# Last main expert slot: the down-projection moves from the two-bank O unit to banks T0 and T1, with matching waits in the result copy and the scatter

A Trainium2 kernel in raw Bass, reviewed for correctness before it was run.

## The reference

~~~python
import math
import jax, jax.numpy as jnp
from jax import lax
import numpy as np
D_MODEL = 1024
BATCH = 1
SEQ = 512
DEPTH = 2
DEC_BATCH = 8
DEC_SEQ = 8
PAST_LEN = 256
PAGE_SIZE = 128
D_MIX = D_MODEL
D_A = D_MIX // 2
H_A = 8
DH_A = D_A // H_A
CHUNK = 128
D_B = D_MIX - D_A
H_B = 4
DV = D_B // H_B
DK = DV // 2
D_QK = H_B * 2 * DK
D_IN = 2 * D_A + 2 * D_QK + D_B
Q_BLOCK = 128
ATTN_SCALE = DK ** -0.5
NEG_INF = -1e30
N_GROUPS = 4
E_PER = 4
N_EXP = N_GROUPS * E_PER
TOP_K = 2
D_E = 256
EPS = 1e-6
kernel_name = "hymba_chunkmlp_diffattn_hmoe_step"
def rmsnorm(x, g):
    xf = x.astype(jnp.float32)
    y = xf * lax.rsqrt(jnp.mean(xf * xf, axis=-1, keepdims=True) + EPS)
    return y.astype(x.dtype) * g
def in_proj(x, g1, w_in, av_g, qn_g, kn_g):
    b, t, _ = x.shape
    z = rmsnorm(x, g1) @ w_in
    a = jax.nn.gelu(z[..., :2 * D_A])
    u = a[..., :D_A]
    va = rmsnorm(a[..., D_A:], av_g)
    q = z[..., 2 * D_A:2 * D_A + D_QK].reshape(b, t, H_B, 2, DK)
    k = z[..., 2 * D_A + D_QK:2 * D_A + 2 * D_QK].reshape(b, t, H_B, 2, DK)
    vb = z[..., 2 * D_A + 2 * D_QK:].reshape(b, t, H_B, DV)
    return u, va, rmsnorm(q, qn_g), rmsnorm(k, kn_g), vb
def masked_ws(ws):
    tril = jnp.tril(jnp.ones((CHUNK, CHUNK), dtype=bool))
    return jnp.where(tril[None], ws, jnp.zeros_like(ws))
def chunk_mix_prompt(va, ws_m, bs):
    b, t, _ = va.shape
    vc = va.reshape(b, t // CHUNK, CHUNK, H_A, DH_A)
    s = jnp.einsum('hts,bcshd->bcthd', ws_m, vc) + bs.T[None, None, :, :, None]
    return s.reshape(b, t, D_A)
def chunk_mix_sample(va, ws_m, bs):
    b, n, _ = va.shape
    vs = va.reshape(b, n, H_A, DH_A)
    s = jnp.einsum('hts,bshd->bthd', ws_m[:, :n, :n], vs) + bs[:, :n].T[None, :, :, None]
    return s.reshape(b, n, D_A)
def diff_lambda(lq1, lk1, lq2, lk2, lam_init):
    f = jnp.float32
    return (jnp.exp(jnp.sum(lq1.astype(f) * lk1.astype(f))) -
            jnp.exp(jnp.sum(lq2.astype(f) * lk2.astype(f))) + lam_init)
def diff_core(q, k, v, mask, lam):
    s = jnp.einsum('bqhmd,bkhmd->bhmqk', q, k).astype(jnp.float32) * ATTN_SCALE
    s = jnp.where(mask[None, None, None], s, NEG_INF)
    p = jax.nn.softmax(s, axis=-1)
    a = p[:, :, 0] - lam * p[:, :, 1]
    return jnp.einsum('bhqk,bkhd->bqhd', a.astype(v.dtype), v)
def attn_prompt(q, k, v, lam):
    b, t = q.shape[:2]
    kpos = jnp.arange(t)
    def blk(i):
        qs = lax.dynamic_slice_in_dim(q, i * Q_BLOCK, Q_BLOCK, axis=1)
        qpos = i * Q_BLOCK + jnp.arange(Q_BLOCK)
        return diff_core(qs, k, v, kpos[None, :] <= qpos[:, None], lam)
    o = lax.map(blk, jnp.arange(t // Q_BLOCK))
    return jnp.moveaxis(o, 0, 1).reshape(b, t, H_B, DV)
def attn_sample(q, k_new, v_new, k_past, v_past, lam):
    n = q.shape[1]
    past = k_past.shape[1]
    k_all = jnp.concatenate([k_past, k_new], axis=1)
    v_all = jnp.concatenate([v_past, v_new], axis=1)
    mask = jnp.concatenate([jnp.ones((n, past), dtype=bool),
                            jnp.tril(jnp.ones((n, n), dtype=bool))], axis=1)
    return diff_core(q, k_all, v_all, mask, lam)
def merge_out(u, s_a, o_b, on_g, lam_init, w_out):
    b, t, _ = u.shape
    a_out = u * s_a
    b_out = (rmsnorm(o_b, on_g) * (1.0 - lam_init)).reshape(b, t, D_B)
    return jnp.concatenate([a_out, b_out], axis=-1) @ w_out
def hier_moe(x, g2, r_g, r_e, w_gate, w_up, w_down):
    b, t, d = x.shape
    h = rmsnorm(x, g2).reshape(b * t, d)
    pg = jax.nn.softmax((h @ r_g).astype(jnp.float32), axis=-1)
    gi = jnp.argmax(pg, axis=-1)
    gw = jnp.max(pg, axis=-1)
    le = (h @ r_e).astype(jnp.float32).reshape(-1, N_GROUPS, E_PER)
    le_sel = jnp.take_along_axis(le, gi[:, None, None], axis=1)[:, 0]
    tw, ti = lax.top_k(jax.nn.softmax(le_sel, axis=-1), TOP_K)
    tw = tw / jnp.sum(tw, axis=-1, keepdims=True)
    eidx = gi[:, None] * E_PER + ti
    gates = jnp.sum(jax.nn.one_hot(eidx, N_EXP, dtype=jnp.float32) * (gw[:, None] * tw)[..., None], axis=1)
    hg = jnp.einsum('nd,edf->nef', h, w_gate)
    hu = jnp.einsum('nd,edf->nef', h, w_up)
    a = jax.nn.silu(hg) * hu * gates.astype(h.dtype)[..., None]
    return jnp.einsum('nef,efd->nd', a, w_down).reshape(b, t, d)
def setup_inputs(seed: int = 0) -> dict:
    key = jax.random.key(seed)
    ks = jax.random.split(key, 26)
    n_pages = PAST_LEN // PAGE_SIZE
    n_used = DEC_BATCH * n_pages
    n_pool = n_used + n_used // 4
    f = jnp.float32
    nrm = lambda k, shape, s: jax.random.normal(k, shape, f) * s
    gain = lambda k, shape: 1.0 + 0.02 * jax.random.normal(k, shape, f)
    page_table = jax.random.permutation(ks[4], n_pool)[:n_used].reshape(DEC_BATCH, n_pages).astype(jnp.int32)
    return {
        "x_prompt": nrm(ks[0], (BATCH, SEQ, D_MODEL), 1.0),
        "x_sample": nrm(ks[1], (DEC_BATCH, DEC_SEQ, D_MODEL), 1.0),
        "cache_k": nrm(ks[2], (DEPTH, n_pool, PAGE_SIZE, H_B, 2 * DK), 1.0),
        "cache_v": nrm(ks[3], (DEPTH, n_pool, PAGE_SIZE, H_B, DV), 1.0),
        "page_table": page_table,
        "norm1_g": gain(ks[5], (DEPTH, D_MODEL)),
        "w_in": nrm(ks[6], (DEPTH, D_MODEL, D_IN), D_MODEL ** -0.5),
        "a_vnorm_g": gain(ks[7], (DEPTH, D_A)),
        "a_ws": nrm(ks[8], (DEPTH, H_A, CHUNK, CHUNK), CHUNK ** -0.5),
        "a_bs": 1.0 + nrm(ks[9], (DEPTH, H_A, CHUNK), 0.02),
        "qn_g": gain(ks[10], (DEPTH, DK)),
        "kn_g": gain(ks[11], (DEPTH, DK)),
        "lam_q1": nrm(ks[12], (DEPTH, DK), 0.1),
        "lam_k1": nrm(ks[13], (DEPTH, DK), 0.1),
        "lam_q2": nrm(ks[14], (DEPTH, DK), 0.1),
        "lam_k2": nrm(ks[15], (DEPTH, DK), 0.1),
        "b_onorm_g": gain(ks[16], (DEPTH, DV)),
        "w_out": nrm(ks[17], (DEPTH, D_MIX, D_MODEL), D_MIX ** -0.5),
        "norm2_g": gain(ks[18], (DEPTH, D_MODEL)),
        "router_g": nrm(ks[19], (DEPTH, D_MODEL, N_GROUPS), D_MODEL ** -0.5),
        "router_e": nrm(ks[20], (DEPTH, D_MODEL, N_EXP), D_MODEL ** -0.5),
        "w_gate": nrm(ks[21], (DEPTH, N_EXP, D_MODEL, D_E), D_MODEL ** -0.5),
        "w_up": nrm(ks[22], (DEPTH, N_EXP, D_MODEL, D_E), D_MODEL ** -0.5),
        "w_down": nrm(ks[23], (DEPTH, N_EXP, D_E, D_MODEL), D_E ** -0.5),
    }
def reference(x_prompt, x_sample, cache_k, cache_v, page_table, norm1_g, w_in, a_vnorm_g, a_ws, a_bs,
              qn_g, kn_g, lam_q1, lam_k1, lam_q2, lam_k2, b_onorm_g, w_out, norm2_g,
              router_g, router_e, w_gate, w_up, w_down):
    xp, xs = x_prompt, x_sample
    db, n_new = xs.shape[:2]
    past_len = page_table.shape[1] * cache_k.shape[2]
    kp_rows, vp_rows, ks_rows, vs_rows, cv_rows = [], [], [], [], []
    for l in range(DEPTH):
        lam_init = 0.8 - 0.6 * math.exp(-0.3 * l)
        lam = diff_lambda(lam_q1[l], lam_k1[l], lam_q2[l], lam_k2[l], lam_init)
        ws_m = masked_ws(a_ws[l])
        u, va, q, k, vb = in_proj(xp, norm1_g[l], w_in[l], a_vnorm_g[l], qn_g[l], kn_g[l])
        s_a = chunk_mix_prompt(va, ws_m, a_bs[l])
        o_b = attn_prompt(q, k, vb, lam)
        xp = xp + merge_out(u, s_a, o_b, b_onorm_g[l], lam_init, w_out[l])
        xp = xp + hier_moe(xp, norm2_g[l], router_g[l], router_e[l], w_gate[l], w_up[l], w_down[l])
        kp_rows.append(k.reshape(k.shape[0], k.shape[1], H_B, 2 * DK))
        vp_rows.append(vb)
        u, va, q, k, vb = in_proj(xs, norm1_g[l], w_in[l], a_vnorm_g[l], qn_g[l], kn_g[l])
        s_a = chunk_mix_sample(va, ws_m, a_bs[l])
        k_past = cache_k[l][page_table].reshape(db, past_len, H_B, 2, DK)
        v_past = cache_v[l][page_table].reshape(db, past_len, H_B, DV)
        o_b = attn_sample(q, k, vb, k_past, v_past, lam)
        xs = xs + merge_out(u, s_a, o_b, b_onorm_g[l], lam_init, w_out[l])
        xs = xs + hier_moe(xs, norm2_g[l], router_g[l], router_e[l], w_gate[l], w_up[l], w_down[l])
        ks_rows.append(k.reshape(db, n_new, H_B, 2 * DK))
        vs_rows.append(vb)
        cv_rows.append(va)
    k_prompt = jnp.stack(kp_rows)
    v_prompt = jnp.stack(vp_rows)
    k_sample = jnp.stack(ks_rows)
    v_sample = jnp.stack(vs_rows)
    chunk_v_sample = jnp.stack(cv_rows)
    return (xp, xs, k_prompt, v_prompt, k_sample, v_sample, chunk_v_sample)
_drawn_inputs = setup_inputs
def setup_inputs(seed=0):
    import zlib
    import numpy as np
    out = dict(_drawn_inputs(seed))
    spreads = {}
    factors = {'a_vnorm_g': 8.108, 'a_bs': 9.624, 'b_onorm_g': 2.966, 'norm2_g': 4.162}
    for name, (base, spread) in spreads.items():
        noise = np.random.default_rng([zlib.crc32(name.encode()), seed]).standard_normal(out[name].shape)
        drawn = base * np.exp(spread * noise) if base else spread * noise
        out[name] = __import__('jax').numpy.asarray(drawn.astype(out[name].dtype))
    for name, factor in factors.items():
        out[name] = (out[name] * factor).astype(out[name].dtype)
    return out
~~~

## The kernel before

This version passed the check below.

Parts that the change does not touch are left out, as marked.

~~~python
import math
from contextlib import ExitStack, contextmanager
import numpy as np
import concourse.bass as bass
from concourse import mybir
ALU = mybir.AluOpType
ACT = mybir.ActivationFunctionType
AX = mybir.AxisListType
F32 = mybir.dt.float32
BF16 = mybir.dt.bfloat16
P = 128
L = 2
D = 1024
KD = D // P
NT = 5
TP = 4
TOK = NT * P
PLACE = (0, 1, 2, 4, 3)
SEQ = (0, 1, 2, TP, TP - 1)
LOW, HIGH = slice(0, P // 2), slice(P // 2, P)
NB, NS = 8, 8
NROW = NB * NS
H = 4
DK, DV = 64, 128
HA, DHA = 8, 64
PAGES = 2
NPOOL = 20
E, G, EG = 16, 4, 4
DE = 256
NR = G + E
EPS = 1e-6
SCALE = DK ** -0.5
W = 512
HALF = KD // 2
PIECE = HALF * W
RING = 6
N_IN = 10
N_OUT = 4
N_DENSE = N_IN + N_OUT
PER_EXPERT = 3
BUFFERS = RING + 4
W_LAYER = N_DENSE + E * PER_EXPERT
EXTRA = 12
PER_LAYER = W_LAYER + EXTRA * PER_EXPERT
SKIP = 65536.0
CREDIT = 8
_PAR = [("g2", KD), ("qn", 1), ("on", 1), ("keep", 1), ("init", 1), ("kn", DK), ("av", W),
        ("lam", 4 * DK), ("bs", 4 * P), ("router", KD * 20)]
PAR = {}
# ... lines 50 to 53 left out
NPAR = _at
C_ID, C_CAUSAL, C_BATCH, C_SPREAD, C_FIRST = (slice(i * P, (i + 1) * P) for i in range(5))
NC32 = 8 * P + 64 + NT * 4 + 32 + E * E + 3 * E
C_TRI = slice(5 * P, 7 * P)
C_IOTA = slice(7 * P, 8 * P + 64)
C_ROWS = slice(8 * P + 64, 8 * P + 64 + NT * 4)
C_SLOTS = slice(C_ROWS.stop, C_ROWS.stop + 32)
C_CLASS = slice(C_SLOTS.stop, C_SLOTS.stop + E * E)
C_TIE, C_BASE, C_CAP = (slice(C_CLASS.stop + i * E, C_CLASS.stop + (i + 1) * E) for i in range(3))
C_MAP0, C_MAP1 = slice(4 * P + 16, 4 * P + 17), slice(4 * P + 17, 4 * P + 18)
B_ID, B_CAUSAL = slice(0, P), slice(P, 2 * P)
PAIRS = NB // 2
STILL = 3
CLASSES = [[0], [1], [2], [e for e in range(STILL, E) if e % EG != EG - 1], [e for e in range(E) if e % EG == EG - 1]]
FIRST_PLACE = [0, 1, 2, STILL, E - G]
SLOTS = [[(0, 0, 128)], [(1, 0, 128)], [(2, 0, 128)], [(3, 0, 128)], [(7, 0, 96), (3, P, 32)], [(4, 0, 128)], [(9, 0, 64), (10, 0, 64)], [(5, 0, 128)],
         [(6, 0, 128)], [(11, 0, 64), (15, 0, 64)], [(8, 0, 96), (12, P, 32)], [(12, 0, 128)], [(13, 0, 128)], [(14, 0, 128)]]
NSLOT = len(SLOTS)
B_SAMPLE = slice(2 * P, 2 * P + PAIRS * P)
B_ONES, B_BEFORE, B_FOLD = (slice((2 + PAIRS + i) * P, (3 + PAIRS + i) * P) for i in range(3))
NC16 = (5 + PAIRS) * P
class Count:
# ... lines 76 to 98 left out
    def at(self, *label, less=0):
        local, names = (self.answers or self).where.get((Count.layer, *label), (1 + less, ()))
        return self.sem, self.value(local - less + (self.begin if self.answers else 0), names)
    def now(self, more=0):
        return self.value(self.local + more, [n for n, _, _ in Count.loops])
TURNS = {"extra": EXTRA // 2 - 1}
# ... lines 105 to 151 left out
def program(nc, totals, d):
    Count.loops, Count.every, Count.layer = [], [], 0
    with ExitStack() as ctx:
        def sb(name, shape, dt=F32):
            return ctx.enter_context(nc.sbuf_tensor(name, shape, dt))
        def count(name, start=0, answers=None):
            return Count(ctx.enter_context(nc.semaphore(name)), name, totals, start, answers)
        h_rows = nc.dram_tensor("h_rows", [TOK, D], F32).ap()
        y_rows = nc.dram_tensor("y_rows", [2 * TOK, D], F32).ap()
# ... lines 161 to 197 left out
        act_sb = cat_cols[:, 1536:2048].rearrange("p (b f) -> p b f", b=2)
        actT = cat_cols[:, 2048:2560].rearrange("p (b f t) -> p b f t", b=2, f=2)
        onehot = cat_cols[:, 2560:3840].bitcast(BF16).rearrange("p (b t s) -> p b t s", b=4, t=NT)
        hs = hT_cols[:, 0:2 * D].rearrange("p (b n) -> p b n", b=2)
        hsT = hT_cols[:, 2 * D:4 * D].rearrange("p (b k t) -> p b k t", b=2, k=KD)
        y_low, y_high = (cols[:, :].rearrange("p (t n) -> p t n", t=NT) for cols in (qk, cat_cols))
        y_sb = hn
        others = [kc[:, :, :, :].rearrange("p c h t -> p (c h t)"), vc[:, :, :, :].rearrange("p c g n -> p (c g n)"),
                  v[:, 0:TP, :].rearrange("p t n -> p (t n)"), kva[:, 0:TP, :].rearrange("p t n -> p (t n)")]
# ... lines 207 to 212 left out
        M = sb("M", [P, NT * E], BF16)
# ... lines 214 to 226 left out
        ps = ctx.enter_context(nc.psum_tensor("ps", [P, 8, 512], F32))
# ... lines 228 to 237 left out
        FIRST = {"S0": 0, "J": 1, "T0": 2, "T1": 3, "S1": 4, "I": 5, "O": 6, "F": 7}
# ... lines 239 to 253 left out
        pool_passed = ctx.enter_context(nc.semaphore("pool_passed"))
# ... lines 255 to 263 left out
        passed = {e: ctx.enter_context(nc.semaphore(f"passed_{e}")) for e in ("sp", "act", "dve", "pe")}
        block = ctx.enter_context(nc.Block())
        GROUPS = [range(0, 1), range(1, 2), range(2, 3), range(3, 7), range(7, 11), range(11, NSLOT)]
        GROUPS += [range(E + 4 * i, E + 4 * i + 4) for i in range(EXTRA // 4)]
        EXTRA_AT = {"e": W_LAYER, "x": W_LAYER + 2 * PER_EXPERT}
        INDEX_AT = {1: 3, 3: 4, 5: 5, 7: 6, 9: 7, 11: 8}
        PLACES_AT = {1: 3, 3: 4, 5: 5, 6: 6, 8: 7, 10: 8}
        LAST = [n for n, parts in enumerate(SLOTS) if parts[0][0] >= E - G][0]
        LOW_AT = {LAST + 1: (0, 1), LAST + 2: (2, 3, 4)}
        def last_slot(b, below=NSLOT):
            return max(n for n in range(below) if n % 2 == b)
        def shares(n):
# ... lines 276 to 285 left out
        USES = []
        for n in range(NSLOT + 1):
            if n < NSLOT:
                USES += [((pos, hf), (n, hf)) for hf in range(2) for pos, _, _ in SLOTS[n]]
            if n >= 1:
                USES += [((pos, 2), (n - 1, 2)) for pos, _, _ in SLOTS[n - 1]]
        LOADS = list(dict.fromkeys(part for part, _ in USES))
        assert len(LOADS) == E * PER_EXPERT
        PIECE_AT = {part: N_DENSE + j for j, part in enumerate(LOADS)}
        LAST_USE = {part: where for part, where in USES}
        PASSED = list(dict.fromkeys(where for _, where in USES))
        FREED = {where: [part for part in LOADS if LAST_USE[part] == where] for where in PASSED}
        GONE = [part for where in PASSED for part in FREED[where]]
        STEADY, EXTRA_BUFFERS = (6, 5, 7, 4, 8, 9, 2, 0, 3, 1), (2, 3, 6, 7, 8, 9)
        AHEAD = [4, 0, 5, 1, 2, 3]
        FIRST_OTHER = [j for j, c in enumerate(STEADY) if c >= RING][0]
# ... lines 302 to 304 left out
        SLOT = [*((i if i < N_IN else i + 2) % RING for i in range(N_DENSE)), *(holds[part] for part in LOADS), *(EXTRA_BUFFERS[j % RING] for j in range(EXTRA * PER_EXPERT))]
        def piece(i):
            return ring[:, SLOT[i], :] if SLOT[i] < RING else others[SLOT[i] - RING]
        def freed_before(i):
# ... lines 309 to 315 left out
        LARGE = {0: [("u", 2)], 1: [("u", 3)], 2: [("us", 0)], 4: [("va", 0)], 6: [("va", 1)], 8: [("va", 2)], 10: [("va", 3)],
                 12: [("y", (0, 0))], 14: [("y", (1, 0))]}
        EARLY = 1
        SMALL = {3: [("ss", 0)], 5: [("pT", 0)], 6: [("so", 0)], 7: [("ss", 1)], 9: [("pT", 1), ("mix", 0)], 10: [("so", 1)],
                 11: [("ss", 2)], 13: [("pT", 2), ("mix", 1)], 14: [("so", 2), ("mix", 2)], 15: [("ss", 3)],
                 16: [("mix", 3)], 17: [("pT", 3), ("wsS", 0)], 18: [("so", 3), ("mix", 4)]}
        FOLD_AT = {n - 1: g for n, works in SMALL.items() for name, g in works if name == "pT"}
        STEPS = TP * H + 3
        SAMPLE_IN = {"kv": "J", "qva": "S0"}
        SAMPLE_OUT = "J"
        HEADS_IN = ("T0", "T1", "O", "T0", "T1")
        def spare_turn(n):
            return f"T{(n + 1) % 2}"
        OT = {0: "T1", 1: "T1", 2: "T0", TP - 1: "T1", TP: "T0"}
        MIX_IN = {t: "F" for t in range(NT)}
        MIX_IN[TP - 1] = spare_turn([n for n, works in SMALL.items() if ("mix", TP - 1) in works][0])
        SO_AT = {g: spare_turn(n) for n, works in SMALL.items() for name, g in works if name == "so"}
        PT_STEPS = [n for n, works in SMALL.items() for name, _ in works if name == "pT"]
        PT_AT = {g: spare_turn(n) for n, works in SMALL.items() for name, g in works if name == "pT"}
# ... lines 335 to 339 left out
        def _(sp):
# ... lines 341 to 346 left out
            for l in layers():
                expert_at = {}
                for i in [*(AHEAD if l else range(RING)), *range(RING, W_LAYER)]:
# ... lines 350 to 369 left out
                    if i >= N_DENSE:
# ... lines 371 to 377 left out
                        else:
                            at = l * W_LAYER + N_DENSE + pos * PER_EXPERT + part
                    sp.dma_start(piece(i), d["w"][bass.DynSlice(at, 1), :, :].rearrange("a p n -> (a p) n")
                                 ).then_inc(*landed[SLOT[i]].inc("w", i, by=16))
                n_extra = extra_slots(sp, "sp")
                def load(key, b, number, q):
                    e = sp.value_load(flags[0:1, bass.DynSlice(number + 1, 1)] if key == "x" else flags[0:1, number + 1:number + 2], min_val=0, max_val=E - 1)
                    for j in range(PER_EXPERT):
                        i = EXTRA_AT[key] + b * PER_EXPERT + j
                        sp.wait_ge(piece_used.sem, l * PER_LAYER + q * (2 * PER_EXPERT) + (max(i - RING + 1, W_LAYER) + CREDIT))
                        sp.dma_start(piece(i),
                                     d["w"][bass.DynSlice(l * W_LAYER + e * PER_EXPERT + (N_DENSE + j), 1), :, :].rearrange("a p n -> (a p) n")
                                     ).then_inc(*landed[SLOT[i]].inc("w", i, by=16))
# ... lines 391 to 400 left out
        def _(pool):
# ... lines 402 to 420 left out
            for l in layers():
                if l:
                    Count.layer = l - 1
                    wait(*read["J"].at("actT", "x", 1))
                    Count.layer = l
                def par_load():
# ... lines 427 to 458 left out
                    wait(*dve_s.at("ssq", t))
                    rsqrt(stat["rsk"][:, 8 * t:8 * t + 8], stat["ssk"][:, 8 * t:8 * t + 8], 8, DK, ("rsq", t))
                def pair_load(load, g):
                    for b in (2 * g, 2 * g + 1):
                        load(b, l)
                def gate_root(t):
                    wait(*act_s.at("ssa", t))
                    at = HIGH if t == TP else slice(0, P)
                    rsqrt(stat["rsa"][at, t:t + 1], stat["ssa"][at, t:t + 1], 1, W, ("rsa", t), at)
                def head_root(t):
                    wait(*dve_s.at("sso", t))
                    rsqrt(stat["rso"][:, 4 * t:4 * t + 4], stat["sso"][:, 4 * t:4 * t + 4], 4, DV, ("rso", t))
                gate_root(TP)
                pair_load(keys_load, 1)
                gate_root(0)
                wait(*dve_s.at("va", NT - 1))
                pool.dma_start(d["cvs"][bass.DynSlice(l, 1), :, :].rearrange("a p n -> (a p) n"), kva[HIGH, TP, :]).then_inc(*va_stored.inc("va", by=16))
                pair_load(values_load, 1)
                gate_root(1)
                pair_load(keys_load, 2)
                head_root(0)
                gate_root(2)
                pair_load(values_load, 2)
                gate_root(3)
                head_root(1)
                pair_load(keys_load, 3)
                pair_load(values_load, 3)
                for t in range(2, NT):
                    head_root(t)
                wait(*full[MIX_IN[TP]].at("mix", TP))
                nc.gpsimd.memset(first_rows, 0.0).then_inc(*pool_c.inc("zero"))
                def gather_first():
                    wait(*h_stored.at("h", TP))
                    wait(*dve_s.at("first_in"))
                    wait(*pool_c.at("zero"))
                    pool.indirect_dma_start(first_rows, None, h_rows[0:TP * P, :], bass.IndirectOffsetOnAxis(ifirst[:, 0:1], 0),
                                            bounds_check=TP * P - 1, oob_is_err=False).then_inc(*hs_in[0].inc("hs", "m", 0, by=16))
                for t in SEQ:
                    if t == SEQ[-1]:
                        gather_first()
                    wait(*act_s.at("ss2", t))
                    rsqrt(stat["rs"][:, t:t + 1], stat["ss"][:, t:t + 1], 1, D, ("rs2", t))
                def gather(b, index, key, landed):
                    if key[0] in "ex":
                        wait(*hs_used[b].at("tr", *key))
                    else:
                        wait(*hs_used[b].at("tr", *(key if key[0] == "m" else ("m", last_slot(b))), less=int(key[0] == "m")))
                    pool.indirect_dma_start(hs[:, b, :], None, h_rows, bass.IndirectOffsetOnAxis(index, 0),
                                            bounds_check=TOK - 1, oob_is_err=False).then_inc(*landed.inc("hs", *key, by=16))
                def scatter(b, index, key, landed):
                    wait(*read["O"].at("down", *key))
                    rows = y_rows[0:TOK, :] if key[0] == "m" and key[1] >= LAST else y_rows
                    pool.indirect_dma_start(rows, bass.IndirectOffsetOnAxis(index, 0), y_sb[:, b, :], None,
                                            bounds_check=rows.shape[0] - 1, oob_is_err=False).then_inc(*landed.inc("y", *key, by=16))
                wait(*h_last.at("h"))
                def gather_main(m):
                    wait(*dve_s.at("rows", min(g for g, es in enumerate(GROUPS) if m in es)))
                    gather(m % 2, igat[:, m:m + 1], ("m", m), hs_in[m % 2])
                for m in range(1, 3):
                    gather_main(m)
                for n in range(NSLOT):
                    if n + 3 < NSLOT:
                        gather_main(n + 3)
                    if n == NSLOT - 2:
                        wait(*dve_s.at("flags"))
                        wait(*dve_s.at("idx", len(GROUPS) - 1))
                        n_extra = pool.value_load(flags[0:1, 0:1], min_val=0, max_val=EXTRA)
                        def first_extra():
                            gather(b, igat[:, E + b:E + b + 1], ("x0", b), hs_inx[b])
                        for b in (1, 0):
                            only_if(pool, n_extra > b, first_extra, uncounted=hs_inx)
                    scatter(n % 2, isca[:, n:n + 1], ("m", n), y_out[n % 2])
                def move(key, b, number, q):
                    def rows_at(table, more, c):
                        if key == "e":
                            return table[:, number + E + more:number + E + more + 1]
                        nc.gpsimd.tensor_copy(icur[:, b, c:c + 1], table[:, bass.DynSlice(number + (E + more), 1)]).then_inc(*pool_c.inc())
                        wait(pool_c.sem, pool_c.now())
                        return icur[:, b, c:c + 1]
                    def next_in():
                        gather(b, rows_at(igat, 2, 0), (key, b), hs_inx[b])
                    wait(*read["O"].at("down", key, b))
                    if (key, b) == ("e", 0):
                        for t in range(NT):
                            wait(*early_in[t].at("early"))
                    scatter(b, rows_at(isca, 0, 1), (key, b), y_outx[b])
                    only_if(pool, n_extra > number + 2, next_in, uncounted=hs_inx)
                extras(pool, n_extra, move, uncounted=[*hs_inx, *y_outx])
        ATT = [(i, h) for i in range(TP) for h in range(H)]
        @block.tensor
        def _(pe):
            pending = []
            def mm(out, lhsT, rhs, start=True, stop=True, inc=None, tr=False, loose=False):
                if tr:
                    ins = pe.transpose(out, lhsT, rhs)
                else:
                    ins = pe.matmul(out, lhsT, rhs, start=start, stop=stop, skip_group_check=loose)
                if inc:
                    ins.then_inc(*inc)
                elif pending:
                    c, label = pending.pop(0)
# ... lines 560 to 585 left out
            for l in layers():
# ... lines 587 to 642 left out
                for t in range(NT):
                    u, n = ("T0", P) if t < TP else ("T1", NROW)
                    if t in (0, TP):
                        claim(u)
# ... lines 647 to 651 left out
                def large(name, j):
                    claim("F")
                    c = 4 if name == "va" else 3
                    for m in range(4) if name == "us" else [j]:
                        for k in range(KD):
# ... lines 657 to 664 left out
                            else:
                                args = bank("F")[:, m * P:m * P + NROW], w[:, m * P:(m + 1) * P], hT[:, k, TP * P:TP * P + NROW]
                            last = k == KD - 1 and (name != "us" or m == 3)
                            mm(*args, start=(k == 0), stop=(k == KD - 1), inc=full["F"].inc(name, j) if last else None)
                            if (name == "us" and m == 3 or (name, j) == ("va", TP - 1)) and k % HALF == HALF - 1:
                                pending.append((piece_used, ()))
                def mix(t):
# ... lines 672 to 763 left out
                for n in range(STEPS):
                    if n < len(ATT):
                        scores(n)
                    if 2 <= n < len(ATT) + 2:
                        turn_probs(n - 2)
                    for name, j in LARGE.get(n, []):
# ... lines 770 to 886 left out
                keep_busy(2)
                logits(TP - 1, (1,))
                first_turn(0)
                first_turn(1)
                keep_busy(1)
                token_ranks(range(NT - 1, NT + 1))
                keep_busy(2)
                first_late()
                def index_rows(g):
                    pe.wait_ge(*dve_s.at("onehot", g))
                    claim("I")
                    for n, s in enumerate(GROUPS[g]):
                        for t in range(NT):
                            ends = n == len(GROUPS[g]) - 1 and t == NT - 1
                            if s >= E:
                                mm(bank("I")[:, n * 4:n * 4 + 4], onehot[:, s % 4, t, :], rows_ofx[:, s - E, t, :],
                                   start=(t == 0), stop=(t == NT - 1), inc=full["I"].inc("idx", g) if ends else None)
                                continue
                            for at, pos in columns(s):
                                mm(bank("I")[at, n * 4:n * 4 + 4], onehot[:, s % 4, t, at], rows_of[:, t, pos, :],
                                   start=(t == 0), stop=(t == NT - 1), inc=full["I"].inc("idx", g) if ends and at.stop == P else None)
                def turn_in(b, key, arrival):
                    pe.wait_ge(*arrival)
                    for hf in range(2):
                        u = f"T{hf}"
                        claim(u)
                        for j in range(HALF):
                            k = hf * HALF + j
                            mm(bank(u)[:, j * P:(j + 1) * P], hs[:, b, k * P:(k + 1) * P], ident, tr=True,
                               inc=full[u].inc("tr", *key, hf) if j == HALF - 1 else None)
                    pending.append((hs_used[b], ("tr", *key)))
                def up(b, key, hf, parts):
                    u = f"S{b}"
                    if hf == 0:
                        claim(u)
                    pe.wait_ge(*read[f"T{hf}"].at("tr", *key, hf))
                    for i in dict.fromkeys(i for _, i in parts):
                        arrived(i)
                    for j in range(HALF):
                        k = hf * HALF + j
                        for at, i in parts:
                            mm(bank(u)[at, :], hsT[:, b, k, at], piece(i)[:, j * W:(j + 1) * W], start=(k == 0), stop=(k == KD - 1),
                               inc=full[u].inc("gu", *key) if (k == KD - 1 and at.stop == P) else None)
                def turn_act(b, key):
                    pe.wait_ge(*read[f"S{b}"].at("gu", *key))
                    claim("J")
                    for f in range(2):
                        mm(bank("J")[:, f * P:(f + 1) * P], act_sb[:, b, f * P:(f + 1) * P], ident, tr=True,
                           inc=full["J"].inc("actT", *key) if f else None)
                def down(b, key, parts):
                    claim("O")
                    pe.wait_ge(*read["J"].at("actT", *key))
                    for i in dict.fromkeys(i for _, i in parts):
                        arrived(i)
                    for c in range(2):
                        for f in range(2):
                            for at, i in parts:
                                mm(bank("O", c)[at, :], actT[:, b, f, at], piece(i)[:, f * D + c * W:f * D + (c + 1) * W], start=(f == 0), stop=(f == 1),
                                   inc=full["O"].inc("down", *key) if (c and f and at.stop == P) else None)
                def weights(n, part):
                    return [(at, PIECE_AT[pos, part]) for at, pos in columns(n)]
                def free(number):
                    for _ in range(number):
                        pending.append((piece_used, ()))
                def flush():
                    claim("T0")
                    while pending:
                        mm(bank("T0")[:, 0:P], ident, ident, tr=True)
                index_rows(1)
                for n in range(NSLOT + 1):
                    b = n % 2
                    if n < NSLOT:
                        up(b, ("m", n), 0, weights(n, 0))
                        free(len(FREED[n, 0]))
                    if n == 0:
                        index_rows(2)
                    if n >= 1:
                        turn_act(1 - b, ("m", n - 1))
                    if n < NSLOT:
                        up(b, ("m", n), 1, weights(n, 1))
                        free(len(FREED[n, 1]))
                    if n == 0:
                        index_rows(0)
                    if n in INDEX_AT:
                        index_rows(INDEX_AT[n])
                    if n + 1 < NSLOT:
                        turn_in(1 - b, ("m", n + 1), hs_in[1 - b].at("hs", "m", n + 1))
                    if n >= 1:
                        down(1 - b, ("m", n - 1), weights(n - 1, 2))
                        free(len(FREED[n - 1, 2]))
                flush()
                n_extra = extra_slots(pe, "pe")
                def slot(key, b, number, q):
                    i = EXTRA_AT[key] + b * PER_EXPERT
                    pe.reg_add(gathered[b], gathered[b], 16)
                    turn_in(b, (key, b), (hs_inx[b].sem, pe.snap(gathered[b])))
                    for hf in range(2):
                        up(b, (key, b), hf, [(slice(0, P), i + hf)])
                        free(1)
                    turn_act(b, (key, b))
                    down(b, (key, b), [(slice(0, P), i + 2)])
                    free(1)
                    flush()
                extras(pe, n_extra, slot)
        @block.scalar
        def _(act):
            def store_rows(t, scaled=False):
                if not scaled:
                    act.wait_ge(*dve_s.at("hn2", t))
# ... lines 996 to 1004 left out
            for l in layers():
# ... lines 1006 to 1035 left out
                act.wait_ge(*pool_c.at("rs1", TP))
                nc.scalar.copy(stat["rs"][HIGH, TP:TP + 1], stat["rs"][LOW, TP:TP + 1]).then_inc(*act_s.inc("rs1"))
                square_heads("k", TP, "J", LOW)
                nc.scalar.mul(kva[LOW, TP, :], bank("J")[LOW, :], stat["rs"][LOW, TP:TP + 1])
# ... lines 1040 to 1067 left out
                for t in range(NT):
                    act.wait_ge(*full[HEADS_IN[t]].at("kT", t))
                    n = NROW if t == TP else P
                    nc.scalar.copy(kT[:, :, t * P:t * P + n], bank(HEADS_IN[t]).rearrange("p (h t) -> p h t", h=H)[:, :, 0:n]).then_inc(*read[HEADS_IN[t]].inc("kT", t))
                large("u", 0)
                act.wait_ge(*par_in.at("par"))
# ... lines 1074 to 1091 left out
                def probs_turned(n):
                    i, h = ATT[n]
                    u = f"T{n % 2}"
                    act.wait_ge(*full[u].at("aT", n))
                    nc.scalar.copy(aT[:, n % 2, 0:i + 1, :], bank(u)[:, 0:(i + 1) * P].rearrange("p (j q) -> p j q", q=P)).then_inc(*read[u].inc("aT", n))
                def exp_table():
                    nc.scalar.activation(stat["tab"], half[:, 0:1], ACT.Exp).then_inc(*act_s.inc("table"))
# ... lines 1099 to 1101 left out
                                         accum_out=stat["sms"][:, g:g + 1]).then_inc(*read["F"].inc("ss", g))
                def sample_turned(g, u):
                    act.wait_ge(*full[u].at("pT", g))
                    for c in range(2):
                        ins = nc.scalar.copy(aTs[:, c, :, :, c * NS:(c + 1) * NS],
                                             bank(u)[:, 0:3 * 64].rearrange("p (j h b t) -> p b j h t", j=3, h=H, b=2)[:, c])
                    ins.then_inc(*read[u].inc("pT", g))
                def sample_values(g, u):
                    act.wait_ge(*full[u].at("so", g))
                    nc.scalar.copy(oS[:, g * DV:(g + 1) * DV], bank(u)[:, 0:DV]).then_inc(*read[u].inc("so", g))
                for n in range(STEPS):
                    if 2 <= n < len(ATT) + 2:
                        probs_turned(n - 2)
                    for name, j in SMALL.get(n, []):
                        if name == "pT":
                            sample_turned(j, spare_turn(n))
                    if n < len(ATT):
                        probs(n)
                    for name, j in LARGE.get(n, []):
                        if name != "y":
                            large(name, j)
                    for name, j in SMALL.get(n, []):
                        if name == "ss":
                            sample_probs(j)
                        if name == "so":
                            sample_values(j, spare_turn(n))
                    if LARGE.get(n, [("y", 0)])[0][0] in ("us", "va") and n + 1 not in PT_STEPS:
                        exp_table()
                for m, t in enumerate(SEQ):
                    if t == SEQ[-1]:
                        store_rows(TP)
                    for n in range(2 if t < TP else 1):
                        act.wait_ge(*read["F" if t < EARLY else f"S{n}" if t < TP else SAMPLE_OUT].at("y", n, t))
                    square("ss2", t, first=(m == 0))
                    if m and t != SEQ[-1]:
                        store_rows(SEQ[m - 1])
                act.wait_ge(*pool_c.at("rs2", TP - 1))
                nc.scalar.mul(hn2[:, TP - 1, :], x[:, TP - 1, :], stat["rs"][:, TP - 1:TP]).then_inc(*act_s.inc("hn2"))
                act.wait_ge(*act_s.at("hn2"))
                store_rows(TP - 1, scaled=True)
                def logits_exp():
                    act.wait_ge(*dve_s.at("lgsub"))
                    nc.scalar.activation(lg[:, :, :], lg[:, :, :], ACT.Exp).then_inc(*act_s.inc("lgexp"))
                def silu(b, key):
                    act.wait_ge(*full[f"S{b}"].at("gu", *key))
                    nc.scalar.activation(sil[:, b, :], bank(f"S{b}")[:, 0:DE], ACT.Silu).then_inc(*act_s.inc("sil", *key))
                def act_turned(b, key):
                    act.wait_ge(*full["J"].at("actT", *key))
                    nc.scalar.copy(actT[:, b, :, :], bank("J")[:, 0:2 * P].rearrange("p (f t) -> p f t", f=2)).then_inc(*read["J"].inc("actT", *key))
                def result(b, key, reused):
                    act.wait_ge(*full["O"].at("down", *key))
                    if reused:
                        act.wait_ge(*y_out[b].at("y", "m", last_slot(b) if key[0] in "ex" else key[1] - 2))
                    nc.scalar.copy(y_sb[:, b, :], ps[:, 6:8, :].rearrange("p a n -> p (a n)")).then_inc(*read["O"].inc("down", *key))
                for n in range(NSLOT + 1):
                    if n >= 1:
                        act_turned((n - 1) % 2, ("m", n - 1))
                    if n < NSLOT:
                        silu(n % 2, ("m", n))
                    if n == 2:
                        logits_exp()
                    if n in LOW_AT:
                        for b in range(2):
                            act.wait_ge(*y_out[b].at("y", "m", last_slot(b, LAST)))
                        for t in LOW_AT[n]:
                            rows = NROW if t == TP else P
                            act.dma_start(y_low[0:rows, t, :], y_rows[TOK + PLACE[t] * P:TOK + PLACE[t] * P + rows, :]).then_inc(*early_in[t].inc("early", by=16))
                    if n >= 1:
                        result((n - 1) % 2, ("m", n - 1), n >= 3)
                n_extra = extra_slots(act, "act")
                def slot(key, b, number, q):
                    silu(b, (key, b))
                    act_turned(b, (key, b))
                    result(b, (key, b), True)
                    act.reg_add(scattered[b], scattered[b], 16)
                    act.wait_ge(y_outx[b].sem, act.snap(scattered[b]))
                    act.sem_inc(passed["act"], 1)
                def high_load(t):
                    n = NROW if t == TP else P
                    act.dma_start(y_high[0:n, t, :], y_rows[PLACE[t] * P:PLACE[t] * P + n, :]).then_inc(*high_in[t].inc("high", by=16))
                def scattered_mains():
                    for b in range(2):
                        act.wait_ge(*y_out[b].at("y", "m", last_slot(b)))
                    act.wait_ge(*full["O"].at("down", "x", 1))
                def load_again():
                    scattered_mains()
                    for t in range(NT + 2):
                        if t < NT:
                            n = NROW if t == TP else P
                            act.wait_ge(*dve_s.at("low", t))
                            act.dma_start(y_low[0:n, t, :], y_rows[TOK + PLACE[t] * P:TOK + PLACE[t] * P + n, :]).then_inc(*low_in[t].inc("low", by=16))
                        if t >= 2:
                            high_load(t - 2)
                def load_high():
                    scattered_mains()
                    for t in range(NT):
                        high_load(t)
                extras(act, n_extra, slot, done=load_again, otherwise=load_high)
        @block.vector
        def _(dve):
            vec = nc.vector
            def link(ins):
                ins.then_inc(*dve_c.inc())
                dve.wait_ge(dve_c.sem, dve_c.now())
# ... lines 1206 to 1232 left out
            for l in layers():
# ... lines 1234 to 1262 left out
                vec.tensor_reduce(stat["lam"][:, 0:2], groups(tmp[:, 0:2 * DK], 2, DK), AX.X, ALU.add).then_inc(*dve_s.inc("lamdot"))
                dve.wait_ge(*full["T0"].at("roots"))
                vec.tensor_copy(roots[:, 0:TP * P], bank("T0")).then_inc(*read["T0"].inc("roots"))
                dve.wait_ge(*full["T1"].at("roots"))
                vec.tensor_copy(roots[:, TP * P:TP * P + NROW], bank("T1")[:, 0:NROW]).then_inc(*read["T1"].inc("roots"))
                link(vec.memset(hn[:, 0, :], 0.0))
                for t in range(2, NT):
# ... lines 1270 to 1410 left out
                VA_AT = {2: [4], 5: [0], 7: [1], 9: [2], 11: [3]}
                for n in range(STEPS):
                    if n >= 10 and n % 4 == 2:
                        head_turned((n - 10) // 4)
                    if n >= 7 and n % 4 == 3:
                        head_out((n - 7) // 4)
                    if n < len(ATT):
                        biggest(n)
                    if 1 <= n <= len(ATT) and n - 1 not in LARGE:
                        combine(n - 1)
                    for name, j in SMALL.get(n, []):
# ... lines 1422 to 1577 left out
                def index(g):
                    dve.wait_ge(*full["I"].at("idx", g))
                    n = len(GROUPS[g])
                    cols = bank("I")[:, 0:4 * n].rearrange("p (s c) -> p s c", c=4)
                    s0 = GROUPS[g][0]
# ... lines 1583 to 1695 left out
                index(2)
                for n in range(NSLOT):
                    if n == 1:
                        index(0)
# ... lines 1700 to 1711 left out
                    if n in INDEX_AT:
                        index(INDEX_AT[n])
                    if n + 1 < NSLOT:
                        in_turned((n + 1) % 2, ("m", n + 1))
                    gated(n % 2, ("m", n))
                    for t in LOW_AT.get(n - 1, ()):
                        add_low(t)
                for t in LOW_AT[NSLOT - 1]:
                    add_low(t)
                n_extra = extra_slots(dve, "dve")
# ... lines 1722 to 1744 left out
_SHAPES = [("yp", (4 * P, D)), ("ys", (NROW, D)), ("kp", (L, TP, P, W)), ("vp", (L, TP, P, W)), ("ks", (L, NROW, W)),
# ... lines 1746 to 1827 left out
def build(nc, arrays, totals):
    d = {n: nc.dram_tensor(f"in_{n}", v.shape, mybir.dt.from_np(v.dtype), kind="ExternalInput").ap() for n, v in arrays.items()}
    for n, shape in _SHAPES:
        d[n] = nc.dram_tensor(f"out_{n}", shape, F32, kind="ExternalOutput").ap()
# ... lines 1832 to 1846 left out
~~~

## The change

The last main slot has no later slot to turn in, so banks T0 and T1 are idle when its down-projection runs. The change writes the two 512-column halves of that product into T0 and T1, each with its own `full` and `read` count. ScalarE can then copy the first half while TensorE still computes the second, and TensorE need not wait for the O pair to be released. The scatter of that slot waits for both halves; every other slot keeps the O path.

~~~diff
--- before.py
+++ after.py
@@ -505,9 +505,10 @@
                         wait(*hs_used[b].at("tr", *(key if key[0] == "m" else ("m", last_slot(b))), less=int(key[0] == "m")))
                     pool.indirect_dma_start(hs[:, b, :], None, h_rows, bass.IndirectOffsetOnAxis(index, 0),
                                             bounds_check=TOK - 1, oob_is_err=False).then_inc(*landed.inc("hs", *key, by=16))
                 def scatter(b, index, key, landed):
-                    wait(*read["O"].at("down", *key))
+                    for u in ("T0", "T1") if key == ("m", NSLOT - 1) else ("O",):
+                        wait(*read[u].at("down", *key))
                     rows = y_rows[0:TOK, :] if key[0] == "m" and key[1] >= LAST else y_rows
                     pool.indirect_dma_start(rows, bass.IndirectOffsetOnAxis(index, 0), y_sb[:, b, :], None,
                                             bounds_check=rows.shape[0] - 1, oob_is_err=False).then_inc(*landed.inc("y", *key, by=16))
                 wait(*h_last.at("h"))
@@ -933,17 +934,20 @@
                     for f in range(2):
                         mm(bank("J")[:, f * P:(f + 1) * P], act_sb[:, b, f * P:(f + 1) * P], ident, tr=True,
                            inc=full["J"].inc("actT", *key) if f else None)
                 def down(b, key, parts):
-                    claim("O")
+                    out = ("T0", "T1") if key == ("m", NSLOT - 1) else ("O",)
+                    for u in out:
+                        claim(u)
                     pe.wait_ge(*read["J"].at("actT", *key))
                     for i in dict.fromkeys(i for _, i in parts):
                         arrived(i)
                     for c in range(2):
                         for f in range(2):
                             for at, i in parts:
-                                mm(bank("O", c)[at, :], actT[:, b, f, at], piece(i)[:, f * D + c * W:f * D + (c + 1) * W], start=(f == 0), stop=(f == 1),
-                                   inc=full["O"].inc("down", *key) if (c and f and at.stop == P) else None)
+                                u, k = (out[c], 0) if len(out) == 2 else ("O", c)
+                                mm(bank(u, k)[at, :], actT[:, b, f, at], piece(i)[:, f * D + c * W:f * D + (c + 1) * W], start=(f == 0), stop=(f == 1),
+                                   inc=full[u].inc("down", *key) if ((c or len(out) == 2) and f and at.stop == P) else None)
                 def weights(n, part):
                     return [(at, PIECE_AT[pos, part]) for at, pos in columns(n)]
                 def free(number):
                     for _ in range(number):
@@ -1148,11 +1152,17 @@
                 def act_turned(b, key):
                     act.wait_ge(*full["J"].at("actT", *key))
                     nc.scalar.copy(actT[:, b, :, :], bank("J")[:, 0:2 * P].rearrange("p (f t) -> p f t", f=2)).then_inc(*read["J"].inc("actT", *key))
                 def result(b, key, reused):
-                    act.wait_ge(*full["O"].at("down", *key))
+                    ends = key == ("m", NSLOT - 1)
+                    act.wait_ge(*full["T0" if ends else "O"].at("down", *key))
                     if reused:
                         act.wait_ge(*y_out[b].at("y", "m", last_slot(b) if key[0] in "ex" else key[1] - 2))
+                    if ends:
+                        nc.scalar.copy(y_sb[:, b, 0:W], bank("T0")).then_inc(*read["T0"].inc("down", *key))
+                        act.wait_ge(*full["T1"].at("down", *key))
+                        nc.scalar.copy(y_sb[:, b, W:D], bank("T1")).then_inc(*read["T1"].inc("down", *key))
+                        return
                     nc.scalar.copy(y_sb[:, b, :], ps[:, 6:8, :].rearrange("p a n -> p (a n)")).then_inc(*read["O"].inc("down", *key))
                 for n in range(NSLOT + 1):
                     if n >= 1:
                         act_turned((n - 1) % 2, ("m", n - 1))
~~~

## The check

The check is the build for the chip, then a run in the instruction-level simulator with its race detector on. The run must end, and the outputs must be finite and agree with the reference within bounds. The ways it can end:

A. it passes
B. a data race: two accesses to the same memory (SBUF, PSUM or DRAM) that nothing orders, a PSUM bank conflict among them
C. a semaphore race: a wait that different increments can meet, or an increment or clear that is not ordered with a wait and can change what the wait sees
D. deadlock or hang: instructions wait on each other for ever, whether the build finds the cycle, the simulator stops, or the run times out
E. NaN or inf turns up in an output or on the way
F. wrong values: finite, but they differ from the reference by more than the check allows
G. a read of memory that was never written or still holds another tile's data, or an access out of bounds
H. the build refuses the kernel: no space, an operand or instruction that the hardware rules do not allow, or a check of the builder such as low-precision accumulation
I. the chip stops the program with an error

## The review, before the run

**Banks and claims.** `NSLOT` is 14, so the changed key is `("m", 13)`. T0 and T1 were last filled by `turn_in` of slot 13 at n = 12. There is no `turn_in` at n = 13 or 14, and `index_rows` uses I. VectorE reads both banks in `in_turned`. The new `claim(u)` for both units comes before the matmuls, so the old data is gone. ScalarE reads T0 while TensorE writes T1, which are different banks. Safe.

**Shapes and arithmetic.** Slot 13 is `[(14, 0, 128)]`, one part of 128 rows. Each bank receives 512 fp32 columns, with `start` at f = 0 and `stop` at f = 1. `y_sb[:, b, 0:W]` and `W:D` cover all 1024 columns. The conditional tuple `u, k` parses as intended.

**Count balance.** T0 and T1 each gain one `full` and one `read`; O loses one of each. `read[u].at` takes its place from the labels of `full`, so both label sets agree. The visible waiters of slot 13 are `result` and `scatter`, and both were changed.

**Pending increments.** The four matmuls of this slot now carry two counted increments, leaving two carriers instead of three. `flush` issues whatever is left. Safe.

**Deadlock.** `flush` claims T0 and so now waits for ScalarE's first copy. That copy waits for `y_out` of slot 11. Pool issues that scatter before its `flags` wait at n = 12, and nothing there needs `flush`. No cycle.

**actT reuse.** `scattered_mains` waits for `full["O"].at("down", "x", 1)`, which no longer includes slot 13. ScalarE has already waited for `full["T1"]` in program order, so the overwrite of `actT` by `y_high` is still covered.

**Least trusted: who increments `read["T0"]` and `read["T1"]` around the extra slots.** SP waits for `l * PER_LAYER + ...`, where PER_LAYER counts all 12 extra slots. An engine that skips extras must therefore make up the missing increments, and the `uncounted=` lists name the exceptions.

The visible code fits one scheme: each engine makes up the counts its own body would have raised. In an extra slot, VectorE's `in_turned` raises `read["T0"]` and `read["T1"]`. With no extras, VectorE would add 12 to each.

Before the change, VectorE was the only engine raising these two counts from the main slots through the extras. ScalarE alone raised J and O. The made-up increments therefore followed the same engine's real ones.

Now ScalarE's `.then_inc(*read["T0"].inc("down", *key))` is the last real increment before that point. Let v be the count after slot 13's turn-in reads. Pool's scatter and TensorE's `flush` wait for v + 1, meant to come from ScalarE. VectorE's skip can carry the semaphore from v to v + 12 without it.

After `gated(13)`, VectorE has only `add_low` of five tiles, which wait for early loads, then `extra_slots`. No visible line there depends on ScalarE's copy of slot 13. The early loads are issued before `result` of slots 11 and 12.

If the skip comes first, the scatter may read `y_sb` before the copy, and `flush` may write T0 under ScalarE's read. Even if timing usually favours ScalarE, two unordered engines can satisfy one wait. T1 has the same exposure through the scatter.

With extras taken there is no fault: TensorE's next claims wait for ScalarE, and VectorE's next read waits for TensorE.

The doubt is the omitted body of `only_if` and `extras`. If the make-up increments follow a wait that covers ScalarE's copy, such as the high-row load, the change is sound. The visible `passed` semaphore shows no sign of being such a barrier.

**Numerics.** The same products and the same accumulation order; no change.

Chances: A 33, B 12, C 44, D 4, E 1, F 3, G 1, H 1, I 1.

Forecast: C.

## The result

The version failed with a semaphore race.

~~~text
SemaphoreRace: DVE (I-10978) increments semaphore 110:read_T0 from 45 to 57 and is not ordered after Pool (I-2600)'s wait for it >= 45, which can be met by Activation (I-8949) (incremented it to 45) and also by this update: on hardware the wait may pass after either.
~~~

## The repair

A later version passed the same check. Against the failing version:

~~~diff
--- before.py
+++ after.py
@@ -500,19 +500,19 @@
                     rsqrt(stat["rs"][:, t:t + 1], stat["ss"][:, t:t + 1], 1, D, ("rs2", t))
                 def gather(b, index, key, landed):
                     if key[0] in "ex":
                         wait(*hs_used[b].at("tr", *key))
                     else:
                         wait(*hs_used[b].at("tr", *(key if key[0] == "m" else ("m", last_slot(b))), less=int(key[0] == "m")))
                     pool.indirect_dma_start(hs[:, b, :], None, h_rows, bass.IndirectOffsetOnAxis(index, 0),
                                             bounds_check=TOK - 1, oob_is_err=False).then_inc(*landed.inc("hs", *key, by=16))
                 def scatter(b, index, key, landed):
-                    for u in ("T0", "T1") if key == ("m", NSLOT - 1) else ("O",):
+                    for u in ("J", "I") if key == ("m", NSLOT - 1) else ("O",):
                         wait(*read[u].at("down", *key))
                     rows = y_rows[0:TOK, :] if key[0] == "m" and key[1] >= LAST else y_rows
                     pool.indirect_dma_start(rows, bass.IndirectOffsetOnAxis(index, 0), y_sb[:, b, :], None,
                                             bounds_check=rows.shape[0] - 1, oob_is_err=False).then_inc(*landed.inc("y", *key, by=16))
                 wait(*h_last.at("h"))
                 def gather_main(m):
                     wait(*dve_s.at("rows", min(g for g, es in enumerate(GROUPS) if m in es)))
                     gather(m % 2, igat[:, m:m + 1], ("m", m), hs_in[m % 2])
                 for m in range(1, 3):
@@ -929,19 +929,19 @@
                             mm(bank(u)[at, :], hsT[:, b, k, at], piece(i)[:, j * W:(j + 1) * W], start=(k == 0), stop=(k == KD - 1),
                                inc=full[u].inc("gu", *key) if (k == KD - 1 and at.stop == P) else None)
                 def turn_act(b, key):
                     pe.wait_ge(*read[f"S{b}"].at("gu", *key))
                     claim("J")
                     for f in range(2):
                         mm(bank("J")[:, f * P:(f + 1) * P], act_sb[:, b, f * P:(f + 1) * P], ident, tr=True,
                            inc=full["J"].inc("actT", *key) if f else None)
                 def down(b, key, parts):
-                    out = ("T0", "T1") if key == ("m", NSLOT - 1) else ("O",)
+                    out = ("J", "I") if key == ("m", NSLOT - 1) else ("O",)
                     for u in out:
                         claim(u)
                     pe.wait_ge(*read["J"].at("actT", *key))
                     for i in dict.fromkeys(i for _, i in parts):
                         arrived(i)
                     for c in range(2):
                         for f in range(2):
                             for at, i in parts:
                                 u, k = (out[c], 0) if len(out) == 2 else ("O", c)
@@ -1148,25 +1148,25 @@
                     nc.scalar.activation(lg[:, :, :], lg[:, :, :], ACT.Exp).then_inc(*act_s.inc("lgexp"))
                 def silu(b, key):
                     act.wait_ge(*full[f"S{b}"].at("gu", *key))
                     nc.scalar.activation(sil[:, b, :], bank(f"S{b}")[:, 0:DE], ACT.Silu).then_inc(*act_s.inc("sil", *key))
                 def act_turned(b, key):
                     act.wait_ge(*full["J"].at("actT", *key))
                     nc.scalar.copy(actT[:, b, :, :], bank("J")[:, 0:2 * P].rearrange("p (f t) -> p f t", f=2)).then_inc(*read["J"].inc("actT", *key))
                 def result(b, key, reused):
                     ends = key == ("m", NSLOT - 1)
-                    act.wait_ge(*full["T0" if ends else "O"].at("down", *key))
+                    act.wait_ge(*full["J" if ends else "O"].at("down", *key))
                     if reused:
                         act.wait_ge(*y_out[b].at("y", "m", last_slot(b) if key[0] in "ex" else key[1] - 2))
                     if ends:
-                        nc.scalar.copy(y_sb[:, b, 0:W], bank("T0")).then_inc(*read["T0"].inc("down", *key))
-                        act.wait_ge(*full["T1"].at("down", *key))
-                        nc.scalar.copy(y_sb[:, b, W:D], bank("T1")).then_inc(*read["T1"].inc("down", *key))
+                        nc.scalar.copy(y_sb[:, b, 0:W], bank("J")).then_inc(*read["J"].inc("down", *key))
+                        act.wait_ge(*full["I"].at("down", *key))
+                        nc.scalar.copy(y_sb[:, b, W:D], bank("I")).then_inc(*read["I"].inc("down", *key))
                         return
                     nc.scalar.copy(y_sb[:, b, :], ps[:, 6:8, :].rearrange("p a n -> p (a n)")).then_inc(*read["O"].inc("down", *key))
                 for n in range(NSLOT + 1):
                     if n >= 1:
                         act_turned((n - 1) % 2, ("m", n - 1))
                     if n < NSLOT:
                         silu(n % 2, ("m", n))
                     if n == 2:
                         logits_exp()
~~~

## Which parts matter

Each of these was run through the same check:

- only the part of the repair at lines 509 to 509 (from `for u in ("T0", "T1") if key == ("m", NSLOT - 1) else ("O",):`) of the failing version: failed with a data race ("RaceCondition: Single-core race (core 0) / WRITE(hn) without proper synchronization with prior op READ(hn) that updates y_out1 to 112, but this WRITE only waited on y_out1 >= 96. The prior op is SDMA packets on SWDGE queue 0 (qPoolDynamic) engines 0,1,2,3,4,5,6,7,8,9,10,11,12,13,14,15 (#72 on engine 0). / Prior Instruction I-2605 :  PL DMACopy out=[dt.float32@y_rows_set:[[1024, 640], [1, 1024]]] in=[dt.float32@hn_set+1024:[[2048, 128], [1, 1024]], dt.uint32@isca_set+13:[[28, 128], [1, 1]], R[Pool_val_639_2603]] queue=qPoolDynamic mode=Copy oob_is_err=Fal")
- only the part of the repair at lines 938 to 938 (from `out = ("T0", "T1") if key == ("m", NSLOT - 1) else ("O",)`) of the failing version: failed with a data race ("PsumBankConflict: PSUM bank conflict (core 0): Activation READ(ps) and the earlier PE WRITE(ps) both use PSUM bank 2, partitions 0-31, and nothing orders them: the earlier instruction is PE instruction #1468 and engine Activation is only synchronized with PE instructions through #1463. Two engines may not access one 2048-byte PSUM bank within the same 32-partition quadrant at the same time, reads included and whether or not their bytes overlap (here partitions 0-127 on PE and 0-127 on Activation): the bank is one single-ported RAM per partition and the h")
- only the part of the repair at lines 1161 to 1163 (from `nc.scalar.copy(y_sb[:, b, 0:W], bank("T0")).then_inc(*read["T0"].inc("`) of the failing version: failed with a data race ("RaceCondition: Single-core race (core 0) / READ(hn) without proper synchronization with prior op WRITE(hn) which is Activation instruction #186, but this READ is only synchronized with Activation instructions through #184. The current op is SDMA packets on SWDGE queue 0 (qPoolDynamic) engines 0,1,2,3,4,5,6,7,8,9,10,11,12,13,14,15 (#72 on engine 0). / Prior Instruction I-8949 : ACT TensorCopy wait:S[y_out1]>=96 out=[dt.float32@hn_set+1024:[[2048, 128], [1, 512]]] in=[dt.float32@ps_set+512:[[4096, 128], [1, 512]]]  update:S[read_J]++1")
- the repair without its part at lines 509 to 509 (from `for u in ("T0", "T1") if key == ("m", NSLOT - 1) else ("O",):`) of the failing version: failed with a data race ("RaceCondition: Single-core race (core 0) / WRITE(hn) without proper synchronization with prior op READ(hn) that updates y_out1 to 112, but this WRITE only waited on y_out1 >= 96. The prior op is SDMA packets on SWDGE queue 0 (qPoolDynamic) engines 0,1,2,3,4,5,6,7,8,9,10,11,12,13,14,15 (#72 on engine 0). / Prior Instruction I-2605 :  PL DMACopy out=[dt.float32@y_rows_set:[[1024, 640], [1, 1024]]] in=[dt.float32@hn_set+1024:[[2048, 128], [1, 1024]], dt.uint32@isca_set+13:[[28, 128], [1, 1]], R[Pool_val_639_2603]] queue=qPoolDynamic mode=Copy oob_is_err=Fal")
- the repair without its part at lines 938 to 938 (from `out = ("T0", "T1") if key == ("m", NSLOT - 1) else ("O",)`) of the failing version: failed with a data race ("RaceCondition: Single-core race (core 0) / READ(hn) without proper synchronization with prior op WRITE(hn) which is Activation instruction #186, but this READ is only synchronized with Activation instructions through #184. The current op is SDMA packets on SWDGE queue 0 (qPoolDynamic) engines 0,1,2,3,4,5,6,7,8,9,10,11,12,13,14,15 (#72 on engine 0). / Prior Instruction I-8949 : ACT TensorCopy wait:S[y_out1]>=96 out=[dt.float32@hn_set+1024:[[2048, 128], [1, 512]]] in=[dt.float32@ps_set+512:[[4096, 128], [1, 512]]]  update:S[read_J]++1")
- the repair without its part at lines 1161 to 1163 (from `nc.scalar.copy(y_sb[:, b, 0:W], bank("T0")).then_inc(*read["T0"].inc("`) of the failing version: failed with a data race ("PsumBankConflict: PSUM bank conflict (core 0): Activation READ(ps) and the earlier PE WRITE(ps) both use PSUM bank 2, partitions 0-31, and nothing orders them: the earlier instruction is PE instruction #1468 and engine Activation is only synchronized with PE instructions through #1465. Two engines may not access one 2048-byte PSUM bank within the same 32-partition quadrant at the same time, reads included and whether or not their bytes overlap (here partitions 0-127 on PE and 0-127 on Activation): the bank is one single-ported RAM per partition and the h")

## Why

The failing version makes ScalarE raise two counts that VectorE raises in every expert slot. The lines are `nc.scalar.copy(y_sb[:, b, 0:W], bank("T0")).then_inc(*read["T0"].inc("down", *key))`, its T1 twin, and the matching Pool wait `for u in ("T0", "T1") if key == ("m", NSLOT - 1) else ("O",):`.

The message gives the arithmetic. `read_T0` stands at 44 before the slot-13 copy. Activation's I-8949 brings it to 45, and Pool's I-2600 waits for `>= 45`. DVE's I-10978 then adds 12 at once, from 45 to 57.

`EXTRA` is 12, and each extra slot reads T0 once after its turn-in. The jump therefore fits VectorE making up, in one step, the reads of twelve extra slots that did not run. The code that emits it is omitted.

If VectorE came first, 44 would become 56, and Pool's wait would pass with no copy made. The simulated run happened to take ScalarE first.

Nothing visible holds VectorE back. Between `gated(13)` and `extra_slots` it has only the `add_low` calls, whose `early` loads ScalarE issues at n = 12 and n = 13. The slot-13 copy comes at n = 14. T1 has the same shape, and so does the claim of T0 in `flush`; the tool printed one report, on T0 and Pool's wait.

The repair moves the two halves to J and I.
- In the slots, `read["J"]` is raised by ScalarE itself, in `act_turned`. Any make-up there follows ScalarE's own copy in program order, as it did on O before the change.
- I is used by `index_rows`, whose last group, 8, comes at n = 11 (`INDEX_AT`). No extra slot uses I, so nothing is left to make up.

In the visible code no other engine's lump can meet the new waits, so the reported fault is removed and not merely silenced. The idea of splitting the product over two single banks stays.

The runs of parts show that the three sites, scatter wait, `down` and `result`, work only as one change. Each alone fails with a data race, and so does the repair without any one.
- **Scatter wait differs from the rest.** The copy waits for `y_out1 >= 96`, while the scatter with `isca_set+13` has already taken it to 112. Counted from zero, 96 is the sixth odd slot (11) and 112 the seventh (13), so the scatter ran before its data was copied. `at` explains this: a label that `full` never raised falls back to a count of 1 above `begin`.
- **`result` still copies from T0 while `down` writes J.** ScalarE reads bank 2, which is T0, against an unordered TensorE write.
- **Only the copies moved.** ScalarE no longer raises `read_T0` for this slot, yet the scatter passed its waits and read `hn` unsynchronised. That fits VectorE's 12 meeting the waits, but the text does not name the source.

These parts fail because the names no longer match. The last one also fits the original exposure, since VectorE's 12 is what could have let its scatter pass. The new wait `act.wait_ge(*full["J" if ends else "O"].at("down", *key))` was not run alone. The matmul indexing, the `inc` condition and the `return` are unchanged and have no part in the fault.

The evidence does not show the make-up code itself, nor whether ScalarE's lump on J waits for its copies to complete.

## On a chip

It would do harm there if VectorE's addition of 12 to `read_T0`, and the like addition inferred for `read_T1`, landed before ScalarE's copies: Pool's T0 and T1 waits could both pass, and the scatter could send old or half-written `y_sb` rows to `y_rows`. This rests on the code, on the tool's counts and on the overview page of the Trainium skill, which says the engines run independently and are ordered only through semaphores. How often the timing would allow it is not shown.

## The review in hindsight

The forecast was right, for the right reason. The deciding step was to ask who else raises the count that Pool now waits on: "VectorE's skip can carry the semaphore from v to v + 12 without it." The tool reports that jump of 12, on that semaphore, against Pool's wait.

It followed from lines that could be seen: `EXTRA = 12`, a load wait in units of `PER_LAYER` that presumes full counts, and ScalarE's early loads at n = 12 and 13, ahead of its copy at n = 14. The last of these closed the one visible way VectorE could have been held back. The comparison with O and J, where "the made-up increments therefore followed the same engine's real ones", also says why no other engine's make-up can meet the repair's wait on J.

The review left open whether a barrier stood in the omitted body of `extras`; the printed code could not answer that, and the run did.

## What to carry to other kernels

When a copy moves to another bank, check the semaphore that goes with the bank as well: list every engine that raises it afterwards, including lump increments that make up for skipped work. If a second engine can carry the count past a waiter's threshold without the event it waits for, the wait proves nothing. Look for a unit whose later increments come from the same engine, or that the skipped code never uses. For the same engine, check also that the later increment waits for the copy to complete: by the page "PSUM — Partial Sum Buffer" of the Trainium skill, an increment that the sequencer makes by itself can fire while an earlier engine instruction is still running. Change producer, reader and waiter together: here every partial rename that was run raced.
